# A change to a kernel

A Trainium2 kernel in Tile. Each change is traced through the code before it is run; then its result is given, and at the end why.

## The inputs

From the reference program:

~~~python
D_MODEL = 1024
BATCH = 1
SEQ = 2048
DEPTH = 1
DEC_BATCH = 1
DEC_SEQ = 32
PAST_LEN = 256
CHUNK = 64
BAND_CHUNKS = 8
A_WINDOW = BAND_CHUNKS * CHUNK
N_HEADS_A = 8
HEAD_DIM_A = 64
WIDTH_A = N_HEADS_A * HEAD_DIM_A
REL_CLIP = 256
N_HEADS_B = 4
KEY_DIM_B = 64
VAL_DIM_B = 128
WIDTH_BK = N_HEADS_B * KEY_DIM_B
WIDTH_BV = N_HEADS_B * VAL_DIM_B
GATE_RANK = 16
GATE_TAU = 16.0
GLA_BLOCK = 16
N_MEM = 256
N_HEADS_MEM = 4
HEAD_DIM_MEM = D_MODEL // N_HEADS_MEM
D_FF = -(-(8 * D_MODEL) // (3 * 256)) * 256
MIX_WIDTH = WIDTH_A + WIDTH_BV
IN_SIZES = (WIDTH_A, WIDTH_A, WIDTH_A, WIDTH_BK, WIDTH_BK, WIDTH_BV, GATE_RANK, WIDTH_BV)
IN_OFFSETS = tuple(int(v) for v in np.cumsum(IN_SIZES)[:-1])
IN_WIDTH = sum(IN_SIZES)
EPS = 1e-6
kernel_name = "hybrid_chunkband_gla_stream_step"
_drawn_inputs = setup_inputs
def setup_inputs(seed: int = 0) -> dict:
    key = jax.random.key(seed)
    ks = iter(jax.random.split(key, 40))
    nrm = lambda shape, scale: jax.random.normal(next(ks), shape, jnp.float32) * scale
    gain = lambda shape: 1.0 + nrm(shape, 0.05)
    a_keep = min(A_WINDOW, PAST_LEN)
    L = DEPTH
    return {
        "x_prompt": nrm((BATCH, SEQ, D_MODEL), 1.0),
        "x_sample": nrm((DEC_BATCH, DEC_SEQ, D_MODEL), 1.0),
        "mem_prompt": nrm((BATCH, N_MEM, D_MODEL), 1.0),
        "cache_a_k": nrm((L, DEC_BATCH, a_keep, N_HEADS_A, HEAD_DIM_A), 1.0),
        "cache_a_v": nrm((L, DEC_BATCH, a_keep, N_HEADS_A, HEAD_DIM_A), 1.0),
        "state_gla": nrm((L, DEC_BATCH, N_HEADS_B, KEY_DIM_B, VAL_DIM_B), 1.0),
        "cache_mem_k": nrm((L, DEC_BATCH, N_MEM, N_HEADS_MEM, HEAD_DIM_MEM), 1.0),
        "cache_mem_v": nrm((L, DEC_BATCH, N_MEM, N_HEADS_MEM, HEAD_DIM_MEM), 1.0),
        "g_pre_mix": gain((L, D_MODEL)),
        "w_in": nrm((L, D_MODEL, IN_WIDTH), D_MODEL ** -0.5),
        "rel_bias": nrm((L, N_HEADS_A, 2 * REL_CLIP + 1), 0.2),
        "w_alpha2": nrm((L, GATE_RANK, WIDTH_BK), GATE_RANK ** -0.5),
        "b_alpha": nrm((L, WIDTH_BK), 0.1),
        "g_gla_out": gain((L, WIDTH_BV)),
        "w_o": nrm((L, MIX_WIDTH, D_MODEL), MIX_WIDTH ** -0.5),
        "g_post_mix": gain((L, D_MODEL)),
        "g_pre_mem": gain((L, D_MODEL)),
        "g_mem": gain((L, D_MODEL)),
        "w_mq": nrm((L, D_MODEL, D_MODEL), D_MODEL ** -0.5),
        "w_mk": nrm((L, D_MODEL, D_MODEL), D_MODEL ** -0.5),
        "w_mv": nrm((L, D_MODEL, D_MODEL), D_MODEL ** -0.5),
        "w_mo": nrm((L, D_MODEL, D_MODEL), D_MODEL ** -0.5),
        "g_post_mem": gain((L, D_MODEL)),
        "g_pre_ffn": gain((L, D_MODEL)),
        "w_ffn_gate": nrm((L, D_MODEL, D_FF), D_MODEL ** -0.5),
        "w_ffn_up": nrm((L, D_MODEL, D_FF), D_MODEL ** -0.5),
        "w_ffn_down": nrm((L, D_FF, D_MODEL), D_FF ** -0.5),
        "g_post_ffn": gain((L, D_MODEL)),
    }
def setup_inputs(seed=0):
    import zlib
    import numpy as np
    out = dict(_drawn_inputs(seed))
    spreads = {}
    factors = {}
    for name, (base, spread) in spreads.items():
        noise = np.random.default_rng([zlib.crc32(name.encode()), seed]).standard_normal(out[name].shape)
        drawn = base * np.exp(spread * noise) if base else spread * noise
        out[name] = __import__('jax').numpy.asarray(drawn.astype(out[name].dtype))
    for name, factor in factors.items():
        out[name] = (out[name] * factor).astype(out[name].dtype)
    return out
~~~

## The kernel

This version passes the check below. Parts that the changes do not touch are left out, as marked.

~~~python
from contextlib import contextmanager, ExitStack
from functools import partial
from random import Random
from heapq import heapify, heappop, heappush
import concourse.bass as bass
import concourse.tile as tile
from concourse import mybir
from concourse._compat import with_exitstack
F32 = mybir.dt.float32
F32R = mybir.dt.float32r
AF = mybir.ActivationFunctionType
ALU = mybir.AluOpType
AX = mybir.AxisListType
PSUM = bass.MemoryType.PSUM
SBUF = bass.MemoryType.SB
DRAM = bass.MemoryType.DRAM
P = 128
# ... lines 18 to 20 left out
TS = 32
T = TP + TS
HA = 8
HB = 4
# ... lines 25 to 40 left out
class Order:
# ... lines 42 to 56 left out
    def whole(self):
        at = len(self.block.bb.instructions)
        yield
        self.wholes.append((at, len(self.block.bb.instructions)))
    @contextmanager
    def shifted(self, by):
        at = len(self.block.bb.instructions)
# ... lines 64 to 130 left out
    def _cells(ap):
        shape = list(ap.tensor.shape)
# ... lines 133 to 139 left out
        row = 1
        for s in shape[1:]:
            row *= s
        runs = [ap.offset % row]
# ... lines 144 to 170 left out
        self.mode, self.link, self.back_link, last_pe = [], [], [], None
        self.tiles = []
# ... lines 173 to 184 left out
        for at, ins in enumerate(traced):
# ... lines 186 to 267 left out
        same = [x for x in heap if self.mode[x[1]] == mode]
# ... lines 269 to 311 left out
        wanted, mode, since = None, None, {}
# ... lines 313 to 414 left out
    def queue(self):
# ... lines 416 to 420 left out
        for turn in range(self.PASSES + self.DRAWS + 1):
# ... lines 422 to 429 left out
            whole = max(fin)
# ... lines 431 to 449 left out
def encoder_step(ctx, tc, ins, outs):
    nc = tc.nc
    ACT, DVE, POOL, SP = nc.scalar, nc.vector, nc.gpsimd, nc.sync
    PE = nc.tensor
# ... lines 454 to 457 left out
    issue_order = Order(tc)
# ... lines 459 to 461 left out
    with tc.high_priority(offset=2 * PRI):
# ... lines 463 to 476 left out
        (lo_eng or DVE).tensor_tensor(out=lo, in0=src, in1=hi.bitcast(F32), op=ALU.subtract)
    def split_own(m, on_pool):
        ACT.copy(m[:, 0], m[:, 1].bitcast(F32))
        (POOL if on_pool else DVE).tensor_tensor(out=m[:, 1], in0=m[:, 1].bitcast(F32), in1=m[:, 0].bitcast(F32), op=ALU.subtract)
# ... lines 481 to 484 left out
    def norm_fm(pool, pspool, xs, n, name, tag="dense", direct=False):
# ... lines 486 to 492 left out
        acc = pool.tile([P, n], F32, tag="nacc", name=name + "_acc")
# ... lines 494 to 511 left out
        with tc.high_priority(offset=PRI):
# ... lines 513 to 529 left out
        for (lh, ll), (rh, rl) in parts:
# ... lines 531 to 570 left out
    HK = KT // 2
# ... lines 572 to 574 left out
    def add(eng, out, a, b):
        eng.tensor_tensor(out=out, in0=a, in1=b, op=ALU.add)
# ... lines 577 to 606 left out
        with tc.high_priority(offset=2 * PRI):
# ... lines 608 to 610 left out
    with ExitStack() as ph:
# ... lines 612 to 618 left out
        kp = pool("pk", 1)
        px = pool("ppx", 3, space=PSUM)
        py = pool("ppy", 3, space=PSUM)
        pt = pool("ppt", 2, space=PSUM)
        with tc.high_priority(offset=3 * PRI):
# ... lines 624 to 649 left out
                    rst[c] = nrm.tile([P, 400], F32, tag="rs", name=f"xr{b}_{c}")[:, :h]
# ... lines 651 to 727 left out
        def weights_tm(col, low, name, tail):
            W = 264 if low else 256
# ... lines 730 to 763 left out
        def fm_unit(b, ops, col, name):
# ... lines 765 to 773 left out
            X = px.tile([P, 512], F32, tag="px", name=name + "_X")[:, :h]
            Y = py.tile([P, 512], F32, tag="py", name=name + "_Y")[:, :h]
            Z = py.tile([P, 512], F32, tag="py", name=name + "_Z")[:, :h]
# ... lines 777 to 791 left out
        def tm_unit(b, ops, tail, col, low, dst, name):
            s, h = PB[b]
            W = 264 if low else 256
            nt = h // P
            st = [stage(f"{name}_st{c}")[:, : nt * 2 * W].rearrange("p (t a m) -> p t a m", t=nt, a=2) for c in range(2)]
            bank = lambda p_, tag, nm: [p_.tile([P, 512], F32, tag=tag, name=f"{name}_{nm}{t}")[:, :W] for t in range(nt)]
            def seven():
# ... lines 799 to 804 left out
                X, Y = bank(px, "px", "X"), bank(py, "py", "Y")
# ... lines 806 to 825 left out
                Z = bank(py, "py", "Z")
# ... lines 827 to 837 left out
            def eight():
                w = {}
                with tc.high_priority(offset=PRI):
                    for kh in range(2):
                        for kq in range(2):
                            r = wtile(f"{name}_r{kh}{kq}")[:, : 4 * W].rearrange("p (k a m) -> p k a m", k=2, a=2)
                            SP.dma_start(r, ins["w_tma" if low else "w_tmb"][kq, kh].rearrange("p (k a m) -> p k a m", k=2, a=2))
                            for a in range(2):
                                w[a, kh, kq] = wsplit(r[:, :, a], f"{name}_s{kh}{kq}{a}")
                for c in range(2):
                    banks = [bank(px, "px", f"X{c}"), bank(py, "py", f"Y{c}")]
                    for kh in range(2):
                        for t in range(nt):
                            for a in range(2):
                                mm3(banks[a][t], [((ops[kh, c][0][:, k, t * P : t * P + P], ops[kh, c][1][:, k, t * P : t * P + P]), tuple(x[:, k % 2] for x in w[a, kh, k // 2])) for k in range(HK)], kh == 0, kh == 1)
                    for t in range(nt):
                        for a in range(2):
                            out(ACT.mul, st[c][:, t, a], banks[a][t], r0[:, c, h + t : h + t + 1])
            T = seven() if b else eight()
            lt = kp.tile([16, 800], F32, tag="lt", name=name + "_low") if low else None
# ... lines 858 to 871 left out
            if tail is not None:
                sl = cpp.tile([P, 800], F32, tag="cp", name=name + "_tail")[:32, : 2 * W].rearrange("p (a m) -> p a m", a=2)
                for a in range(2):
                    ACT.copy(sl[:, a], T[a][:32, :W])
# ... lines 876 to 881 left out
            if low:
                lh, ll = (cpp.tile([P, 800], F32R, tag="cp", name=f"{name}_low{i}")[:16, : 2 * h] for i in range(2))
                split(lh, ll, lt[:, : 2 * h])
                for i, part in enumerate((lh, lh, ll)):
                    SP.dma_start(glow[b][16 * i : 16 * i + 16], part.bitcast(F32))
        def queries(b, ops, u):
            st = fm_unit(b, ops, u * 256, f"wqa{b}_{u}")
            n = st.shape[2]
            hi = stage(f"qh{b}_{u}", F32R)[:, : 2 * n].rearrange("p (a n) -> p a n", a=2)
            lo = stage(f"ql{b}_{u}", F32R)[:, : 2 * n].rearrange("p (a n) -> p a n", a=2)
            for a in range(2):
                c = 2 * u + a
                ACT.mul(hi[:, a], st[:, a], -0.125)
                DVE.scalar_tensor_tensor(out=lo[:, a], in0=st[:, a], scalar=-0.125, in1=hi[:, a].bitcast(F32), op0=ALU.mult, op1=ALU.subtract)
                for e in range(2):
                    own = slice(e * 64, e * 64 + 64)
# ... lines 898 to 900 left out
        def keys(b, ops, u):
            st = fm_unit(b, ops, 512 + u * 256, f"wka{b}_{u}")
            n = st.shape[2]
            hi = stage(f"kh{b}_{u}", F32R)[:, : 2 * n].rearrange("p (a n) -> p a n", a=2)
            lo = stage(f"kl{b}_{u}", F32R)[:, : 2 * n].rearrange("p (a n) -> p a n", a=2)
            for a in range(2):
                c = 2 * u + a
                split(hi[:, a], lo[:, a], st[:, a])
                for e in range(2):
                    own, oth = slice(e * 64, e * 64 + 64), slice(64 - e * 64, 128 - e * 64)
# ... lines 911 to 920 left out
        def gates(b, ops, u):
            st = fm_unit(b, ops, 2576 + u * 256, f"wr{b}_{u}")
            for a in range(2):
# ... lines 924 to 928 left out
                DVE.scalar_tensor_tensor(out=st[:, a], in0=st[:, a], scalar=ggla[:, c : c + 1], in1=sg, op0=ALU.mult, op1=ALU.mult)
                SP.dma_start(sgd[b][c * P : (c + 1) * P, :], st[:, a])
        def bias_rows():
# ... lines 932 to 936 left out
            DVE.tensor_scalar(out=rb[:, 1], in0=rb[:, 0], scalar1=rb[:, 0, 0:1], scalar2=-1.0, op0=ALU.subtract, op1=ALU.mult)
            SP.dma_start(biasd, rb[:, 1])
        def bias_copies(h):
            row = biasd[h : h + 1, 256:]
            SP.dma_start(turned_rows[h], bass.AP(tensor=row.tensor, offset=row.offset, ap=[[0, P], [1, 512]]))
        def mem_norm():
# ... lines 943 to 949 left out
            def scale():
# ... lines 951 to 956 left out
                for kh in range(2):
                    for kk in range(HK):
                        k = kh * HK + kk
                        DVE.scalar_tensor_tensor(out=raw[kh][:, kk], in0=raw[kh][:, kk], scalar=gains["g_mem"][:, k : k + 1], in1=r, op0=ALU.mult, op1=ALU.mult)
# ... lines 961 to 963 left out
        with tc.high_priority(offset=2 * PRI):
# ... lines 965 to 988 left out
    DVE.tensor_scalar(out=g16, in0=gains["g_pre_mem"], scalar1=0.0625, scalar2=None, op0=ALU.mult)
    wph = ctx.enter_context(ExitStack())
    wp = wph.enter_context(tc.tile_pool(name="wpool", bufs=4, **RW))
    with ExitStack() as ph:
# ... lines 993 to 998 left out
        kp = pool("ac", 1)
        up = pool("au", 4)
        PRT, RCP = 4, 1
        gp = pool("ag", 1)
        pb = pool("apb", 2, space=PSUM)
        pq = pool("apq", 2, space=PSUM)
        po_ = pool("apo", 1, space=PSUM)
        pm = pool("apm", 2, space=PSUM)
        pd = pool("apd", 1, space=PSUM)
        def xtile(name):
            return xp.tile([P, 1088], F32, tag="xw", name=name)
        def load_mov(src, n, name, order=range(KT), on_pool=True):
            mv = {}
            for k in order:
                mv[k] = mp.tile([P, 2, 544], F32R, tag="mov", name=f"{name}_{k}")
                SP.dma_start(mv[k][:, 1, :n].bitcast(F32), src[k * P : (k + 1) * P])
                split_own(mv[k][:, :, :n], on_pool)
            return mv
        def split_k(ks, kraw):
            for e in range(2):
                own, oth = slice(e * 64, e * 64 + 64), slice(64 - e * 64, 128 - e * 64)
# ... lines 1020 to 1036 stand in the diff
            ws = xp.tile([P, 1088], F32R, tag="xw", name="wal_s")
            split(ws[:17, :256], ws[:17, 256:512], wf[:17, :256])
            for r0, r1, e, at in ((0, 16, 0, 0), (0, 16, 1, 16), (0, 16, 0, 32), (16, 17, 0, 48), (16, 17, 1, 49)):
                SP.dma_start(wal[at : at + r1 - r0].bitcast(F32), ws[r0:r1, e * 256 : e * 256 + 256].bitcast(F32))
        near = kp.tile([P, HA, 384], F32, name="near")
        far = kp.tile([P, 256], F32, name="far")
        POOL.memset(far, 0.0)
        POOL.memset(far[64:128, 0:64], BIG)
        def near_bias(h):
            src = turned_rows[h][0:1, P - 1 :]
            SP.dma_start(near[:, h], bass.AP(tensor=src.tensor, offset=src.offset, ap=[[511, P], [1, 384]]))
            POOL.memset(near[0:64, h, 320:384], BIG)
        def soft_unit(halves, nq, ncol, total, name):
            sb = up.tile([P, 640], F32, tag="sb", name=name + "_sb")
            mn = up.tile([P, 4], F32, tag="mn", name=name + "_mn")
            c0 = 0
            for i, (ps, nb) in enumerate(halves):
                w = ps.shape[1]
                DVE.tensor_tensor_reduce(out=sb[:nq, c0 : c0 + w], in0=ps, in1=nb, scale=1.0, scalar=3.0e38 if i == 0 else mn[:nq, 3:4], op0=ALU.add, op1=ALU.min, accum_out=mn[:nq, 0:1] if i == len(halves) - 1 else mn[:nq, 3:4])
# ... lines 1056 to 1059 left out
        qbs = [kp.tile([P, 4, 256], F32R, name=f"qbuf{i}") for i in range(2)]
        for q in qbs:
            for e in range(2):
                POOL.memset(q[64 - e * 64 : 128 - e * 64, 2 + e].bitcast(F32), 0.0)
        def load_q(t, n, c, name):
# ... lines 1065 to 1068 left out
            for e in range(2):
                own = slice(e * 64, e * 64 + 64)
# ... lines 1071 to 1079 left out
        def inverse(sm, n, name):
            inv = up.tile([P, 2, 64], F32, tag="rec", name=name, bufs=3)
            v = sm[:n]
            ACT.activation(inv[:n], bass.AP(tensor=v.tensor, offset=v.offset, ap=[v.ap[0], [1, 2], [0, 64]]), AF.Ln)
            return inv
        def take(dst, po, invs, n):
# ... lines 1086 to 1090 left out
            DVE.tensor_tensor(out=dst, in0=po[:, :m], in1=rec[:, :m], op=ALU.mult)
# ... lines 1092 to 1103 left out
        def direct(k, src, c0):
            w = src.shape[-1]
# ... lines 1106 to 1108 left out
        def band_group(t0, c):
# ... lines 1110 to 1122 left out
            def unit(tt, e):
# ... lines 1124 to 1130 left out
                def first():
                    m = max(ncol - 384, 0)
                    halves = []
                    for lo, hi in ((0, m), (m, ncol)) if ncol > 512 else ((0, ncol),):
                        ps = pb.tile([P, 512], F32, tag="band", name=f"s{t}_{h}_{lo}")
                        scores(ps[:, : hi - lo], g["q"], g["ks"], e, tt * P, P, k0 + lo, hi - lo)
                        if lo < m:
                            halves.append((ps[:, :m], far[:, 256 - m :]))
                        if hi > m:
                            halves.append((ps[:, m - lo : hi - lo], near[:, h, 384 - (ncol - m) :]))
                    if e == 0:
                        g["sm", tt] = up.tile([P, 2], F32, tag="sums", name=f"sm{t}_{c}")
                    u["pr"] = soft_unit(halves, P, ncol, g["sm", tt][:, e : e + 1], f"u{t}_{h}")
# ... lines 1144 to 1148 left out
                def third():
                    if e and tt:
                        po = po_.tile([P, 512], F32, tag="po", name=f"po{t}_{c}")
                        with issue_order.whole():
# ... lines 1153 to 1164 left out
        def band_sample(c):
            NK = NMEM + TS
            bl, n0 = len(PB) - 1, TP - PB[-1][0]
            g = {}
            def load():
                g["q"] = load_q(TP, TS, c, f"sq_{c}")
# ... lines 1171 to 1174 left out
                SP.dma_start(ks[:, :, NMEM:NK].bitcast(F32), kad[bl][c][:, :, n0 : n0 + TS])
                v = g["v"] = lp.tile([P, 6, P], F32, tag="v", name=f"sv_{c}")
                SP.dma_start(v[:, 0:2], ins["cache_a_v"][0, 0].rearrange("(j p) h d -> p j (h d)", p=P)[:, :, c * P : (c + 1) * P])
                SP.dma_start(v[:TS, 2], vad[bl][n0 : n0 + TS, c * P : (c + 1) * P])
                g["osb"] = lp.tile([P, 256], F32, tag="osb", name=f"so_{c}", bufs=2)
            def unit(e):
                h = 2 * c + e
                u = {}
                def first():
                    ps = pb.tile([P, 512], F32, tag="band", name=f"ss_{h}")
                    scores(ps[:TS, :NK], g["q"], g["ks"], e, 0, TS, 0, NK)
                    if e == 0:
                        g["sm"] = up.tile([P, 2], F32, tag="sums", name=f"ssm_{c}")
                    u["pr"] = soft_unit([(ps[:TS, :NK], near[:TS, h, :NK])], TS, NK, g["sm"][:, e : e + 1], f"su_{h}")
                    if e:
                        g["inv"] = inverse(g["sm"], TS, f"sinv_{c}")
                def second():
                    g["prt", e] = up.tile([P, 5, P], F32, tag="prt", bufs=PRT, name=f"sprt_{h}")
                    transposed(u["pr"], g["prt", e], [(0, P), (P, P), (2 * P, TS)], TS, f"spt_{h}")
                def third():
                    if e:
                        po = po_.tile([P, 512], F32, tag="po", name=f"spo_{c}")
                        values(po, g["v"], [g["prt", x] for x in range(2)], [P, P, TS], TS)
                        take(g["osb"][:, :TS], po, [g["inv"]], TS)
                        if c in last_mv:
                            direct(c, g["osb"][:, :TS], 512)
                        else:
                            SP.dma_start(od[-1][c * P : (c + 1) * P, 512:], g["osb"][:, :TS])
                return first, second, third
            return load, [unit(e) for e in range(2)]
        state = kp.tile([P, 2, 2, P], F32, name="gla_state")
        DVE.memset(state, 0.0)
        state_s = kp.tile([P, 2, 2, P], F32, name="gla_state_s")
# ... lines 1208 to 1210 left out
        def gla_tile(tk, n, st, name):
            (b, lo, hi, _), = pieces(PBLK, tk, tk + n)
            ga = gp.tile([P, P], F32R, tag="ga", name=name + "_ga", bufs=2)
            POOL.memset(ga.bitcast(F32), 1.0)
            SP.dma_start(ga[:48, :n].bitcast(F32), glow[b][:, lo:hi])
            kq = gp.tile([P, 2, 2, P], F32, tag="kq", name=name + "_kq", bufs=2)
            for f in range(2):
                SP.dma_start(kq[:, f, 0, :n], kbd[b][f][:, lo:hi])
                SP.dma_start(kq[:, f, 1, :n], qbd[b][f][:, lo:hi])
            v = gp.tile([P, 512], F32, tag="gv", name=name + "_v", bufs=2)
            SP.dma_start(v[:n], vbd[b][lo:hi])
            sg = gp.tile([P, 4, P], F32, tag="sg", name=name + "_sg", bufs=2)
            SP.dma_start(sg[:, :, :n], sgd[b][:, lo:hi].rearrange("(c p) n -> p c n", p=P))
            (b, lo, hi_, _), = pieces(BLK, tk, tk + n)
            yield
            zps = pm.tile([P, 512], F32, tag="gla", name=name + "_z")
            PE.matmul(zps[:n, :256], lhsT=ga[:, :n], rhs=wal, start=True, stop=True)
            la = gp.tile([P, 2, 256], F32, tag="la", name=name + "_la")
            laR = gp.tile([P, 2, 256], F32R, tag="laR", name=name + "_laR")
            DVE.tensor_scalar(out=la[:n, 0], in0=zps[:n, :256], scalar1=0.0, scalar2=None, op0=ALU.min)
            DVE.scalar_tensor_tensor(out=la[:n, 1], in0=la[:n, 0], scalar=2.0, in1=zps[:n, :256], op0=ALU.mult, op1=ALU.subtract)
# ... lines 1232 to 1234 left out
            if n == P:
                for e, (own, oth) in enumerate(((slice(0, 64), slice(64, 128)), (slice(64, 128), slice(0, 64)))):
# ... lines 1237 to 1240 left out
            yield
            i_suf = 8 if n == P else 2
            l0 = 1 if n == P else 3
            Ws, cqs = [], []
            dec = gp.tile([P, 2], F32, tag="dec", name=name + "_dec", bufs=2)
            for f in range(2):
                W = gp.tile([P, 9, P], F32, tag="W", name=f"{name}_W{f}", bufs=2)
                for i in range(2 if n == P else 1):
                    eps_ = pm.tile([P, 512], F32, tag="gla", name=f"{name}_e{f}{i}")
                    if n == P:
                        ev = eps_.rearrange("p (a b) -> p a b", a=8)
                        PE.matmul(ev, lhsT=laR[:, i, f * P : (f + 1) * P], rhs=tall[:, i], start=True, stop=True)
                        ACT.activation(W[:, i : i + 8, 64 * i : 64 * i + 64], ev, AF.Exp, scale=1.0 / 16.0)
                        if i:
                            yield
                    else:
                        ev = eps_[:, : 8 * n].rearrange("p (a b) -> p a b", a=8)
                        for e in range(2):
                            PE.matmul(ev, lhsT=laR[:n, e, f * P : (f + 1) * P], rhs=tall[:n, 0, :, :n], start=e == 0, stop=e == 1)
                        ACT.activation(W[:, 0:8, :n], ev, AF.Exp, scale=1.0 / 16.0)
                if n == P:
                    POOL.tensor_copy(dec[:, f : f + 1], W[:, 1, P - 1 : P])
                for l in range(l0, 8):
                    h = 64 >> (l - 1)
                    k0 = kq[:, f, 0, :]
                    both = bass.AP(tensor=k0.tensor, offset=k0.offset, ap=[k0.ap[0], [P + h, 2], [2 * h, n // (2 * h)], [1, h]])
                    wl = W[:, l, :n].rearrange("p (b s i) -> p s b i", s=2, i=h)
                    POOL.tensor_tensor(out=wl, in0=wl, in1=both, op=ALU.mult)
                cq = gp.tile([P, P], F32, tag="cq", name=f"{name}_cq{f}", bufs=4)
                if n == P:
                    POOL.tensor_tensor(out=cq[:, :64], in0=W[:, 0, :64], in1=kq[:, f, 1, :64], op=ALU.mult)
                    ACT.mul(cq[:, 64:], W[:, 1, 64:], W[:, 0, 63:64])
                    POOL.tensor_tensor(out=W[:, 8, 64:], in0=W[:, 8, 64:], in1=kq[:, f, 0, 64:], op=ALU.mult)
                    ACT.mul(W[:, 8, :64], W[:, 1, :64], dec[:, f : f + 1])
                    POOL.tensor_tensor(out=dec[:, f : f + 1], in0=dec[:, f : f + 1], in1=W[:, 0, 63:64], op=ALU.mult)
                else:
                    POOL.tensor_tensor(out=cq[:, :n], in0=W[:, 0, :n], in1=kq[:, f, 1, :n], op=ALU.mult)
                    POOL.tensor_tensor(out=W[:, i_suf, :n], in0=W[:, i_suf, :n], in1=kq[:, f, 0, :n], op=ALU.mult)
                    POOL.tensor_copy(dec[:, f : f + 1], W[:, 0, n - 1 : n])
# ... lines 1280 to 1317 stand in the diff
            kd = gp.tile([P, 2, P], F32, tag="kd", name=f"{name}_kd")
            ACT.copy(kd[:n], tps[:n, 0:2])
            yield
            ops_ = pm.tile([P, 4, P], F32, tag="gla", name=f"{name}_o")
# ... lines 1322 to 1328 stand in the diff
            DVE.tensor_reduce(out=sm[:n, 0:4], in_=ob[:n], axis=AX.X, op=ALU.add)
            ACT.activation(sm[:n, 4:8], sm[:n, 0:4], AF.Ln, bias=eps_t[:n], scale=1.0 / P)
            ACT.activation(sm[:n, 4:8], sm[:n, 4:8], AF.Exp, scale=-0.5)
            for h in range(4):
                DVE.tensor_scalar(out=ob[:n, h], in0=ops_[:n, h], scalar1=sm[:n, 4 + h : 5 + h], scalar2=None, op0=ALU.mult)
            yield
            sts = pm.tile([P, 2, P], F32, tag="gla", name=f"{name}_st")
            for f in range(2):
                for e in range(2):
                    h = 2 * f + e
                    rs = slice(e * 64, e * 64 + 64)
                    PE.matmul(sts[rs, f, :], lhsT=kd[:n, f, rs], rhs=v[:n, h * P : (h + 1) * P], start=True, stop=True)
            for f in range(2):
                for e in range(2):
                    rs = slice(e * 64, e * 64 + 64)
                    DVE.scalar_tensor_tensor(out=st[rs, f, e, :], in0=st[rs, f, e, :], scalar=dec[rs, f : f + 1], in1=sts[rs, f, :], op0=ALU.mult, op1=ALU.add)
            yield
            tts = pm.tile([P, 4, P], F32, tag="gla", name=name + "_tt")
            for h in range(4):
                PE.transpose(tts[:, h, :n], ob[:n, h], ident[:n, :n])
            DVE.tensor_tensor(out=sg[:, :, :n], in0=tts[:, :, :n], in1=sg[:, :, :n], op=ALU.mult)
# ... lines 1350 to 1358 left out
        def mm3_steps(ps, parts, size=8):
            seq = [x for (lh, ll), (rh, rl) in parts for x in ((lh, rh), (lh, rl), (ll, rh))]
            for i, (a, b) in enumerate(seq):
                PE.matmul(ps, lhsT=a, rhs=b, start=i == 0, stop=i == len(seq) - 1)
                if i % size == size - 1 and i < len(seq) - 1:
                    yield
        def out_proj(b):
# ... lines 1366 to 1383 left out
            def square(k, name):
                if k == 0:
                    ACT.activation(accs[0][:, 0], ys[0], AF.Square)
                else:
                    sq = sp.tile([P, 544], F32, tag="st", name=f"{name}_{b}_{k}")[:, :n]
                    ACT.activation(sq, ys[k], AF.Square)
                    add(DVE if b == NB - 1 else POOL, accs[0][:, 0], accs[0][:, 0], sq)
            def rstd(name):
                acc, c0 = accs[0], 0
                for ci, cn in enumerate(chunks):
                    ps = (pd if b == NB - 1 else pm).tile([P, 512], F32, tag="dense" if b == NB - 1 else "gla", name=f"{name}_{b}_ps{ci}")
                    PE.matmul(ps[:, :cn], lhsT=ones, rhs=acc[:, 0, c0 : c0 + cn], start=True, stop=True)
                    ACT.activation(acc[:, 1, c0 : c0 + cn], ps[:, :cn], AF.Ln, bias=eps_t, scale=1.0 / D)
                    c0 += cn
                ACT.activation(acc[:, 1], acc[:, 1], AF.Exp, scale=-0.5)
            def chunk_last(m, ci, w):
                c0, cn = (0, 256) if ci == 0 else (256, n - 256)
                ps = (pm if ci else pb).tile([P, 512], F32, tag="gla" if ci else "band", name=f"wops{b}_{m}_{ci}")
# ... lines 1402 to 1414 left out
            def tile_m(m):
                w = load_w(wp, ins["w_o"][0], m * P, P, f"wo{b}_{m}")
                c0 = 0
                for ci, cn in enumerate(chunks):
                    ps = pd.tile([P, 512], F32, tag="dense", name=f"wops{b}_{m}_{ci}")
                    yield from mm3_steps(ps[:, :cn], [(w[k], (mv[k][:, 0, c0 : c0 + cn], mv[k][:, 1, c0 : c0 + cn])) for k in order], 8 if len(chunks) == 1 else 12)
                    (ACT.copy if m % 2 else DVE.tensor_copy)(ys[m][:, c0 : c0 + cn], ps[:, :cn])
                    c0 += cn
                    if ci < len(chunks) - 1:
                        yield
                square(m, "sqa")
            def resid(j):
                acc = accs[0]
                for k in (2 * j, 2 * j + 1):
                    xr = sp.tile([P, 544], F32, tag="hr", name=f"x0r{b}_{k}")[:, :n]
                    SP.dma_start(xr, xt_in[k * P : (k + 1) * P, s : s + n])
                    DVE.scalar_tensor_tensor(out=ys[k], in0=ys[k], scalar=gains["g_post_mix"][:, k : k + 1], in1=acc[:, 1], op0=ALU.mult, op1=ALU.mult)
                    add(DVE if b == NB - 1 else POOL, ys[k], ys[k], xr)
                    SP.dma_start(x1d[b][k * P : (k + 1) * P, :], ys[k])
                    square(k, "sqb")
            def token_rstd():
                acc = accs[0]
                t0, nt = s // P, min(n, 512) // P
                ps = (pd if b == NB - 1 else pm).tile([P, 512], F32, tag="dense" if b == NB - 1 else "gla", name=f"rt_{b}")
                for i in range(nt):
                    PE.matmul(ps[:, i : i + 1], lhsT=acc[:, 0, i * P : (i + 1) * P], rhs=ones[:, 0:1], start=True, stop=True)
                if n > 512:
                    for h in range(4):
                        PE.matmul(ps[h * TS : (h + 1) * TS, nt : nt + 1], lhsT=acc[:, 0, 512:n], rhs=ones[:, 0:1], start=True, stop=True, skip_group_check=True)
# ... lines 1444 to 1448 left out
        def mem_kv():
# ... lines 1450 to 1456 left out
            def side(src, dram, dst, m):
# ... lines 1458 to 1460 left out
                yield from mm3_steps(ps[:, :NMEM], [(w[k], (mv[k][:, 0, :NMEM], mv[k][:, 1, :NMEM])) for k in range(KT)], 12)
# ... lines 1462 to 1466 left out
        def mem_ops():
# ... lines 1468 to 1475 left out
            def keep(dst, ps, name, i):
                f = sp.tile([P, 544], F32, tag="st", name=name)[:, :512]
                (ACT.copy if i else DVE.tensor_copy)(f, ps)
                SP.dma_start(dst, f.rearrange("p (i n) -> p i n", i=dst.shape[1]))
            def keys(h):
                k = head(mkd, h, f"mqk{h}")
                for c in range(2):
                    w = [piece("w_mq_t", 2 * h + j, c, f"wqt{h}_{c}_{j}") for j in range(2)]
                    for i in range(0, 4, 2):
# ... lines 1485 to 1489 left out
                        yield
            def values(h):
                v = head(mvd, h, f"mvo{h}")
                for c in range(2):
                    w = [piece("w_mo", 2 * h + j, c, f"wmo{h}_{c}_{j}") for j in range(2)]
                    for t in range(2):
# ... lines 1496 to 1499 left out
                        yield
            return [partial(keys, h) for h in range(4)], [partial(values, h) for h in range(4)]
        def steps(items):
            for it in items:
                r = it()
                if r is not None:
                    yield from r
# ... lines 1507 to 1523 left out
        tiles = [gla_tile(t * P, P, state, f"g{t}") for t in range(TP // P)]
# ... lines 1525 to 1546 left out
        with tc.high_priority(offset=PRI):
# ... lines 1548 to 1586 left out
    with ExitStack() as ph:
# ... lines 1588 to 1602 left out
        with ExitStack() as p1:
# ... lines 1604 to 1665 left out
                return sm.tile([P, NMEM], F32, tag="ss", name=name, bufs=2)
# ... lines 1667 to 1711 left out
            tiles, late = [], []
# ... lines 1713 to 1736 left out
        def mem_out(b):
# ... lines 1738 to 1753 left out
            def norm(name):
                r = np_.tile([P, 544], F32, tag="rs", name=f"{name}_{b}_r", bufs=1)[:, :n]
                if b >= BYTOK:
                    return norm_rows(name, r)
                acc = np_.tile([P, 544], F32, tag="nacc", name=f"{name}_{b}_acc")[:, :n]
# ... lines 1759 to 1813 left out
    with ExitStack() as ph:
# ... lines 1815 to 1820 left out
        gp = pool("cg", 4)
# ... lines 1822 to 1826 left out
        def stage(name):
            return gp.tile([P, HK, 348], F32, tag="stage", name=name)
# ... lines 1829 to 1874 left out
        def small(pool, tag, name, bufs):
            return pool.tile([P, 348], F32, tag=tag, name=name, bufs=bufs)
        QS = ((0, 1), (1, 1), (0, 0), (1, 0))
        with tc.high_priority(offset=PRI):
            ops = ffn_ops(0, ffn_raw(0))
        silu = []
        with ExitStack() as gs:
# ... lines 1882 to 1886 left out
            def unit(w, m, n, name, dst):
                X, Y, Z = (pd.tile([P, 512], F32, tag="dense", name=f"{name}_{c}")[:, :n] for c in "XYZ")
# ... lines 1889 to 1903 left out
            def gate_up(b, g):
# ... lines 1905 to 1907 left out
                X = unit(unit_w(ins["w_ffn_gate"][0], g, f"wg{b}_{g}", 0), ops, n, f"pg{b}_{g}", sg)
# ... lines 1909 to 1946 left out
        def down_w(i, m):
            row = []
            with tc.high_priority(offset=PRI):
                for c, (g0, g1) in enumerate(GC):
# ... lines 1951 to 1966 left out
                    if turn[0] % 13 == 12:
                        w = mps[6].tile([P, 2, HK, P], F32R, tag="mov", name=f"wd{i}_{m}_{g0}_s")
                    else:
                        w = wtile(turn[0] % 13 % 2, f"wd{i}_{m}_{g0}_s")
# ... lines 1971 to 1975 left out
        def down_u(i, b):
            row = []
            n = CF[b][1]
            with tc.high_priority(offset=PRI):
# ... lines 1980 to 1987 left out
        def square(ci, b, x):
            n = CF[b][1]
            if (ci, b) not in ssqs:
                ssqs[ci, b] = small(sp, "cp", f"ssq{b}_{ci}", 4)[:, :n] if b == LB else ssum[:, 2 * ci + b, :n]
                sqn[ci, b] = 0
                ACT.activation(ssqs[ci, b], x, AF.Square)
            else:
                sqn[ci, b] += 1
                sq = small(sp, "sg", f"sq{b}_{ci}_{sqn[ci, b]}", SGB)[:, :n]
# ... lines 1997 to 2009 left out
        def finish(ci, b, a):
# ... lines 2011 to 2016 left out
            for k in range(KT):
                DVE.scalar_tensor_tensor(out=a[k], in0=a[k], scalar=gains["g_post_ffn"][:, k : k + 1], in1=r, op0=ALU.mult, op1=ALU.mult)
                add(POOL, a[k], a[k], xr[:, k, :n])
# ... lines 2020 to 2034 left out
        def finish_rows(a, xts):
# ... lines 2036 to 2040 left out
            r = small(sp, "cp", "rl", 4)
# ... lines 2042 to 2050 left out
            for i, (t, tn, dst) in enumerate(rw):
                for hh in range(2):
                    xv = xts[i][:tn, hh * 4 : hh * 4 + 4]
                    DVE.scalar_tensor_tensor(out=xv, in0=pst[i, hh][:tn], scalar=r[:tn, i : i + 1], in1=xv, op0=ALU.mult, op1=ALU.add)
                SP.dma_start(outs["y_l"][dst : dst + tn, :].rearrange("t (a b) -> t a b", a=KT), xts[i][:tn])
        slots = {}
        def slot(tag, b, name=None):
            t = gp.tile([P, HK, 348], F32, tag="stage", name=f"y{tag}{b}") if tag == "T" else xa.tile([P, HK, 348], F32, tag="A" if tag == "C" else tag, name=name or f"y{tag}{b}", bufs=3)
# ... lines 2059 to 2106 left out
                    finish(1, b, [slots["B", b][:, k] for k in range(HK)] + [slots["C", b][:, k] for k in range(HK)])
                elif i == 6:
                    a = [slots["d0", b][:, k] for k in range(HK)] + [T_[:, k] for k in range(HK)]
                    if b < LB:
                        finish(0, b, a)
                    else:
                        finish_rows(a, xts)
    issue_order.queue()
_INS = ["cache_a_v", "state_gla", "cache_mem_v",
        "g_pre_mix", "w_alpha2", "b_alpha", "g_gla_out", "w_o", "g_post_mix", "g_pre_mem", "g_mem",
        "w_mq", "w_mk", "w_mv", "w_mo", "g_post_mem", "g_pre_ffn", "w_ffn_gate", "w_ffn_up", "g_post_ffn"]
TL = 346
FM_COLS = (0, 256, 512, 768, 1536, 1792, 2576, 2832)
_OUTS = [("y_t", (D, T - TL)), ("y_l", (TL, D)), ("ak_t", (512, 544)), ("av_t", (544, 512)),
         ("gla_p", (1, 1, 4, 64, 128)), ("mk_t", (D, NMEM)), ("mv_t", (D, NMEM)),
         ("gla_s", (1, 1, 4, 64, 128))]
# ... lines 2123 to 2129 stand in the diff
        h = 64 >> l
        mid = (c // (2 * h)) * (2 * h) + h
# ... lines 2132 to 2146 stand in the diff
    import concourse.tile as _tile
    from concourse import mybir as _mybir
    from concourse.bass_utils import run_bass_kernel_spmd as _run
    nc = _bacc.Bacc("TRN2", target_bir_lowering=False, num_devices=1)
    arrays, ins, outs = {}, {}, {}
    host = {name: _np.ascontiguousarray(inputs[name]) for name in _INS}
    rows = lambda a, n: _np.ascontiguousarray(_np.asarray(a).reshape(n, -1).T)
    host["x_t"] = _np.ascontiguousarray(_np.concatenate([_np.asarray(inputs["x_prompt"])[0], _np.asarray(inputs["x_sample"])[0]]).T)
    host["mem_t"] = rows(inputs["mem_prompt"], NMEM)
    host["cache_k_t"] = rows(inputs["cache_a_k"], NMEM)
    host["cache_mk_t"] = rows(inputs["cache_mem_k"], NMEM)
    w_in = _np.asarray(inputs["w_in"])[0]
    split4 = lambda a, k, m: a.reshape(-1, k, P, 2, m).transpose(0, 2, 1, 3, 4).reshape(-1, P, 2 * k * m)
    host["w_fm"] = _np.ascontiguousarray(_np.stack([split4(w_in[:, c : c + 256], 4, 128) for c in FM_COLS]))
    va, gl = w_in[:, 1024:1536], w_in[:, 2560:2576]
    halves = lambda a, k, m: split4(a, k, m).reshape(2, 2, P, -1).transpose(1, 0, 2, 3)
    host["w_tma"] = _np.ascontiguousarray(halves(_np.concatenate([va[:, :256], gl, va[:, 256:]], axis=1), 2, 264))
    host["w_tmb"] = _np.ascontiguousarray(halves(w_in[:, 2048:2560], 2, 256))
    host["w_mq_t"] = _np.ascontiguousarray(_np.asarray(inputs["w_mq"]).transpose(0, 2, 1))
    host["w_dn"] = _np.ascontiguousarray(_np.asarray(inputs["w_ffn_down"])[0].reshape(NF // 2, 2, P, KT, P).transpose(1, 3, 2, 0, 4).reshape(2, KT, P, NF // 2 * P))
    host["rel_rev"] = _np.ascontiguousarray(_np.asarray(inputs["rel_bias"])[0, :, ::-1])
    host.update(_constants(_np))
    for name, a in host.items():
        arrays[f"in_{name}_dram"] = a
        ins[name] = nc.dram_tensor(f"in_{name}_dram", a.shape, _mybir.dt.from_np(a.dtype), kind="ExternalInput").ap()
    for i, (name, shape) in enumerate(_OUTS):
        outs[name] = nc.dram_tensor(f"out_{i}_dram", shape, F32, kind="ExternalOutput").ap()
# ... lines 2174 to 2178 left out
    ak = _np.ascontiguousarray(o["ak_t"].T).reshape(1, 1, 544, HA, 64)
    av = o["av_t"].reshape(1, 1, 544, HA, 64)
    return (y[None, :TP], y[None, TP:], ak[:, :, :512], av[:, :, :512], o["gla_p"], _np.ascontiguousarray(o["mk_t"].T).reshape(1, 1, NMEM, 4, 256),
            _np.ascontiguousarray(o["mv_t"].T).reshape(1, 1, NMEM, 4, 256), ak[:, :, 512:], av[:, :, 512:], o["gla_s"])
~~~

## The check

Each version is built for the chip and then run in the instruction-level simulator with its race detector on. The run must end, and the outputs must be finite and agree with the reference within bounds. A version can fail by a data race, a semaphore race, a deadlock, NaN or inf, wrong values, a read of memory that it has not written, or a refusal by the build. The simulator fills memory that was never written with NaN and refuses most reads of bytes that still belong to an earlier tile. Tile gives a tile its slot at its first write; tiles of one tag take their slots in the order in which the code first writes them, while other ready work may be reordered; a deadlock over slots is found when the kernel is built. The race detector takes semaphore waits and drains, with what follows from them, as order. Queue order serves between TensorE's matmuls and transposes, except in the row-tile case below; on another engine it does not order a compute instruction's write after an earlier compute instruction's read, whatever the distance. It also counts as data races, when nothing orders them, two engines on one PSUM bank and 32-partition quadrant, reads included; two matmuls from different row tiles of one tiling mode into one bank and quadrant; and two Pool instructions in which different Q7 cores both read or both write the same 16 partitions, the cores being counted from each operand's start partition. A wait on an engine's compute instruction covers its earlier compute instructions. Most reads of SBUF or PSUM bytes last written under another tensor's name are refused, padding included.

## Change 1, to the kernel above

~~~diff
--- before.py
+++ after.py
@@ -1020,17 +1020,20 @@
                 ACT.copy(ks[own, e], kraw[own])
                 DVE.tensor_tensor(out=ks[oth, e], in0=kraw[own], in1=ks[own, e].bitcast(F32), op=ALU.subtract)
         tall = kp.tile([P, 2, 8, 64], F32R, name="tall")
-        gmask = kp.tile([P, 7, 64], F32, name="gmask")
-        at_p = [kp.tile([P, P], F32, name=f"at{h}") for h in range(HB)]
-        for h in range(HB):
-            POOL.memset(at_p[h][64:128, 0:64], 0.0)
+        gmask = kp.tile([P, 448], F32, name="gmask")
+        at_p = kp.tile([P, HB, P], F32, name="at")
+        POOL.memset(at_p[64:128, :, 0:64], 0.0)
+        pick = kp.tile([P, 2], F32, name="pick")
+        POOL.memset(pick, 0.0)
+        for e in range(2):
+            POOL.memset(pick[e * 64 : e * 64 + 64, e : e + 1], 1.0)
         wal = kp.tile([P, 256], F32R, name="wal")
         POOL.memset(wal.bitcast(F32), 0.0)
         def gla_consts():
             tall_f = xtile("tall_f0")
             SP.dma_start(tall_f[:, : 8 * P], ins["c_tall"])
             DVE.tensor_copy(tall, tall_f[:, : 8 * P].rearrange("p (e a b) -> p e a b", e=2, a=8))
-            SP.dma_start(gmask.rearrange("p a b -> p (a b)"), ins["c_mask"])
+            SP.dma_start(gmask, ins["c_mask"])
             wf = xtile("wal_f")
             SP.dma_start(wf[:16, :256], ins["w_alpha2"][0])
             SP.dma_start(wf[16:17, :256], ins["b_alpha"])
@@ -1280,38 +1283,57 @@
                 Ws.append(W)
                 cqs.append(cq)
                 yield
-            for f in range(2):
+            twice = lambda v: bass.AP(tensor=v.tensor, offset=v.offset, ap=[v.ap[0], [0, 2], v.ap[1]])
+            halves = [slice(0, 64), slice(64, 128)]
+            def score(f, banks, at):
                 W = Ws[f]
-                hs = [(2 * f + e, slice(e * 64, e * 64 + 64), pm.tile([P, 8, 64], F32, tag="gla", name=f"{name}_s{2 * f + e}")) for e in range(2)]
-                if n == P:
-                    with issue_order.whole():
-                        for h, rs, sps in hs:
-                            PE.matmul(sps[0:64, 7, :], lhsT=W[rs, 1, 0:64], rhs=W[rs, 1, 64:128], start=True, stop=True)
-                        for li in range(7):
-                            for bk in (slice(0, 64), slice(64, 128)):
-                                for h, rs, sps in hs:
-                                    lh, rh = (W[rs, 2 + li, bk], W[rs, 2 + li, bk]) if li < 6 else (kq[rs, f, 0, bk], kq[rs, f, 1, bk])
-                                    PE.matmul(sps[bk, li, :], lhsT=lh, rhs=rh, start=True, stop=True)
-                else:
-                    for li in range(6):
-                        for h, rs, sps in hs:
-                            lh, rh = (W[rs, 3 + li, :n], W[rs, 3 + li, :n]) if li < 5 else (kq[rs, f, 0, :n], kq[rs, f, 1, :n])
-                            PE.matmul(sps[:n, li, :n], lhsT=lh, rhs=rh, start=True, stop=True)
-                for h, rs, sps in hs:
-                    ms = gp.tile([P, 7, 64], F32, tag="ms", name=f"{name}_ms{h}")
-                    at = at_p[h]
-                    if n == P:
-                        DVE.tensor_copy(at[0:64, 64:128], sps[0:64, 7, :])
-                        DVE.tensor_tensor(out=ms, in0=sps[:, 0:7, :], in1=gmask, op=ALU.mult)
-                        add(POOL, ms[:, 0:3], ms[:, 0:3], ms[:, 3:6])
-                        add(POOL, ms[:, 0], ms[:, 0], ms[:, 1])
-                        add(POOL, ms[:, 2], ms[:, 2], ms[:, 6])
-                        for bk in (slice(0, 64), slice(64, 128)):
-                            add(POOL, at[bk, bk], ms[bk, 0], ms[bk, 2])
-                    else:
-                        DVE.tensor_tensor(out=ms[:n, 0:6, :n], in0=sps[:n, 0:6, :n], in1=gmask[:n, 1:7, :n], op=ALU.mult)
-                        DVE.tensor_reduce(out=at[:n, :n], in_=ms[:n, 0:6, :n].rearrange("p a b -> p b a"), axis=AX.X, op=ALU.add)
-                yield
+                PE.matmul(banks[0][:, at + 224 : at + 226], lhsT=kq[:, f, 0], rhs=pick, start=True, stop=True)
+                for j, bk in enumerate(halves):
+                    for e, rs in enumerate(halves):
+                        PE.matmul(banks[e][bk, at + 192 : at + 224], lhsT=W[rs, 1, 0:64], rhs=W[rs, 1, 64 + 32 * j : 96 + 32 * j], start=True, stop=True)
+                for li in range(6):
+                    for bk in halves:
+                        for e, rs in enumerate(halves):
+                            late = W[rs, 2 + li, bk].rearrange("p (b s i) -> p s b i", s=2, i=32 >> li)[:, 1]
+                            PE.matmul(banks[e][bk, at + li * 32 : at + li * 32 + 32], lhsT=W[rs, 2 + li, bk], rhs=late, start=True, stop=True)
+            def gather(bank, d, at2, i):
+                m = at2.shape[1]
+                s3 = bank[:, : m * 256].rearrange("p (f c) -> p f c", f=m)
+                for j, bk in enumerate(halves):
+                    DVE.tensor_copy(at2[0:64, :, 64 + 32 * j : 96 + 32 * j], s3[bk, :, 192:224])
+                ms = gp.tile([P, 2, 192], F32, tag="ms", name=f"{name}_ms{i}")[:, :m]
+                DVE.tensor_tensor(out=ms, in0=s3[:, :, 0:192], in1=twice(gmask[:, 0:192])[:, :m], op=ALU.mult)
+                acc = gp.tile([P, 2, 64], F32, tag="acc", name=f"{name}_acc{i}")[:, :m]
+                DVE.tensor_tensor(out=acc, in0=twice(gmask[:, 192:256])[:, :m], in1=bass.AP(tensor=d.tensor, offset=d.offset, ap=[d.ap[0], [256, m], [0, 64]]), op=ALU.mult)
+                for li in range(6):
+                    h = 32 >> li
+                    av = acc.rearrange("p f (b s i) -> p f s b i", s=2, i=h)[:, :, 1]
+                    add(POOL, av, av, ms[:, :, li * 32 : li * 32 + 32].rearrange("p f (b i) -> p f b i", i=h))
+                for bk in halves:
+                    POOL.tensor_copy(at2[bk, :, bk], acc[bk])
+            if n == P:
+                for f in range(2):
+                    POOL.tensor_tensor(out=kq[:, f, 0], in0=kq[:, f, 0], in1=kq[:, f, 1], op=ALU.mult)
+                banks = [pm.tile([P, 512], F32, tag="gla", name=f"{name}_s{e}") for e in range(2)]
+                with issue_order.whole():
+                    for f in range(2):
+                        score(f, banks, 256 * f)
+                for e in range(2):
+                    gather(banks[e], banks[0][:, 224 + e : 225 + e], at_p[:, e::2], e)
+                    yield
+            else:
+                banks = [pm.tile([P, 2, 256], F32, tag="gla", name=f"{name}_s{e}") for e in range(2)]
+                for li in range(6):
+                    for f in range(2):
+                        for e, rs in enumerate(halves):
+                            lh, rh = (Ws[f][rs, 3 + li, :n], Ws[f][rs, 3 + li, :n]) if li < 5 else (kq[rs, f, 0, :n], kq[rs, f, 1, :n])
+                            PE.matmul(banks[e][:n, f, li * n : li * n + n], lhsT=lh, rhs=rh, start=True, stop=True)
+                for e in range(2):
+                    ms = gp.tile([P, 2, 192], F32, tag="ms", name=f"{name}_ms{e}")
+                    DVE.tensor_tensor(out=ms[:n], in0=banks[e][:n, :, 0:192], in1=twice(gmask[:n, 256:448]), op=ALU.mult)
+                    for f in range(2):
+                        DVE.tensor_reduce(out=at_p[:n, 2 * f + e, :n], in_=ms[:n, f].rearrange("p (a b) -> p b a", a=6), axis=AX.X, op=ALU.add)
+                    yield
             tps = pm.tile([P, 2, P], F32, tag="gla", name=f"{name}_t")
             for f in range(2):
                 PE.transpose(tps[:n, f, :], Ws[f][:, i_suf, :n], ident)
@@ -1322,7 +1344,7 @@
             for f in range(2):
                 PE.matmul(ops_[:n, 2 * f : 2 * f + 2], lhsT=cqs[f][:, :n], rhs=st[:, f], start=True, stop=False)
                 for h in (2 * f, 2 * f + 1):
-                    PE.matmul(ops_[:n, h], lhsT=at_p[h][:n, :n], rhs=v[:n, h * P : (h + 1) * P], start=False, stop=h % 2 == 1)
+                    PE.matmul(ops_[:n, h], lhsT=at_p[:n, h, :n], rhs=v[:n, h * P : (h + 1) * P], start=False, stop=h % 2 == 1)
             ob = gp.tile([P, 4, P], F32, tag="ob", name=name + "_ob")
             sm = gp.tile([P, 8], F32, tag="sm", name=name + "_sm")
             ACT.activation(ob[:n], ops_[:n], AF.Square)
@@ -2123,7 +2145,9 @@
 def _constants(np):
     i = np.arange(P)
     tall = np.zeros((P, 9, P), np.float32)
-    mask = np.zeros((P, 7, 64), np.float32)
+    mask = np.zeros((P, 448), np.float32)
+    small = mask[:TS, 256:].reshape(TS, 6, TS)
+    j = np.arange(P)[:, None] % 64
     u = i[:, None]
     c = i[None, :]
     for l in range(7):
@@ -2132,15 +2156,19 @@
         second = c >= mid
         tall[:, l + 1, :] = np.where(second, (u >= mid) & (u <= c), (u > c) & (u < mid))
         if l:
-            j, q = u % 64, c[:, :64]
-            mask[:, l - 1, :] = (j // (2 * h) == q // (2 * h)) & (j % (2 * h) < h) & (q % (2 * h) >= h)
-    mask[:, 6, :] = i[:, None] % 64 == i[None, :64]
+            q = c[:, :32]
+            mask[:, 32 * l - 32 : 32 * l] = (j // (2 * h) == q // h) & (j % (2 * h) < h)
+        if l > 1:
+            k, q = u[:TS], c[:, :TS]
+            small[:, l - 2] = (k // (2 * h) == q // (2 * h)) & (k % (2 * h) < h) & (q % (2 * h) >= h)
+    mask[:, 192:256] = j == c[:, :64]
+    small[:, 5] = u[:TS] == c[:, :TS]
     tall[:, 0, :] = u <= c
     tall[:, 8, :] = u > c
     tall = np.stack([tall[a : a + 64, i : i + 8, a : a + 64] for a, i in ((0, 0), (64, 1))], axis=1)
     tall = np.concatenate([tall, tall], axis=0)
     return {"c_ident": np.eye(P, dtype=np.float32),
-            "c_tall": np.ascontiguousarray(tall).reshape(P, -1), "c_mask": mask.reshape(P, -1)}
+            "c_tall": np.ascontiguousarray(tall).reshape(P, -1), "c_mask": mask}
 def kernel(**inputs):
     import numpy as _np
     import concourse.bacc as _bacc
~~~

### Trace

1. Hunks in order.
- Constants: `gmask` becomes [P, 448]. The four `at{h}` tiles become one `at_p` [P, 4, P] with one memset. A new `pick` [P, 2] gets three Pool memsets.
- `gla_consts`: the DMA into `gmask` drops its rearrange.
- Score block: new `score` and `gather`. Two `gla` PSUM tiles now serve both `f`, where there were four. The tag `ms` becomes [P, 2, 192] and a new tag `acc` is [P, 2, 64]. `kq[:, f, 0]` is overwritten in place. The yields move.
- Output matmul: `lhsT=at_p[:n, h, :n]`.
- `_constants`: `mask` becomes [P, 448] with three regions, and `j` is hoisted out of the loop.

2. Is `pick` fully written, and are its writes ordered? `POOL.memset(pick, 0.0)` covers partitions 0-127. The next two cover partitions 0-63 of column 0 and partitions 64-127 of column 1. Counted from its start partition, the third memset has core 0 on partitions 64-79, where the first used core 4. The first and third overlap in bytes, so Tile's write-after-write tracking puts a wait on the first. The second and third share no partitions. The `at_p[64:128, :, 0:64]` memset sits just before, also on partitions 64-127 with shifted cores, but in another tensor. The pair `POOL.memset(far, 0.0)` and `far[64:128, 0:64]` has the same form with overlapping bytes. The result is `pick[p, e] = 1` exactly where `p // 64 == e`.

3. Does the in-place product destroy a value still needed? `kq[:, f, 0] *= kq[:, f, 1]` gives k·q per channel and token. The earlier readers of `kq[:, f, 0]` are `both` in the level loop and `W[:, 8, 64:]`. Both are traced before the product, so Tile orders the write behind them. The later transposes read `Ws[f][:, i_suf, :n]`, not `kq`. The product stands under `if n == P`, so the sample path keeps raw keys.

4. Bank layout for `at` = 0 and 256. Levels fill `at+0..191`, the cross block fills `at+192..223`, and the diagonal fills `at+224..225`, in `banks[0]` only. The highest column is 256+225 = 481, below 512. Every matmul has `start=True, stop=True` on its own columns. The Trainium skill, "PSUM — Partial Sum Buffer", states that such a matmul clears written-bits over the bank but leaves the data. Nothing accumulates here, so earlier columns survive. The diagonal matmul gives `out[token, e] = Σ_p kq[p, token]·pick[p, e]`, the k·q sum of head `2f+e`.

5. Do two row tiles write one bank? The `e=0` operands start at partition 0 and go to `banks[0]`. The `e=1` operands start at partition 64 and go to `banks[1]`. All of these have K=64 and M=64, since `W[rs, 1, 0:64]` is 64 wide. So each bank sees one row tile within that tiling mode. The `pick` matmul has K=128 and M=128, a different tiling mode, and it starts at row 0 like its neighbours in `banks[0]`. The check counts only different row tiles of one mode. In the sample path `banks[e][:n, f, ...]` again pairs bank `e` with row tile `e`, and li=5 ends at column 192.

6. Cross block. `W[rs, 1]` holds keys in columns 0-63 and queries in 64-127 after the l=1 multiply (h=64). For j=0 the queries 64-95 land on partitions 0-63. For j=1 the queries 96-127 land on partitions 64-127. The rows are keys 0-63 both times. The copy `at2[0:64, :, 64+32j : 96+32j] ← s3[bk, :, 192:224]` returns them to key partitions 0-63. For j=1 it reads PSUM from partition 64 and writes SBUF from partition 0, with 64 partitions on each side and quadrant-aligned starts. `split_k` already writes `ks[oth, e]` from `kraw[own]` on VectorE. The Trainium skill does not say that a PSUM source differs in this respect. The operands are legal by partition count and element alignment.

7. Levels against the mask. For li=0, i=32 and b=1, `late` is columns 32-63 of the half, and l=1 gives h=32. The mask is `(j//64 == q//32) & (j%64 < 32)`, that is, keys 0-31. For li=2, h=8 and b=4, compact column q is block q//8, and the mask at l=3 compares `j//16` with `q//8`. For li=5, h=1 and b=32, `late` is the odd columns, and `j//2 == q` with j even. `W[:, 2+li]` was built with `64 >> (l-1)` for l = 2+li, which is `32 >> li`. Mask columns `32l-32 : 32l` equal `li*32` onward. The scatter `av` has shape [P, 2, b, h], three free dims, and column `b·2h + h + i` receives compact column `b·h + i`. The two views agree.

8. Diagonal term. `d = banks[0][:, 224+e : 225+e]` with pattern `[[256, 2], [0, 64]]` reads columns 224+e and 480+e. The step 256 is below the 512-element row, so it stays in the bank. Both columns were written on all 128 partitions by the `pick` matmuls. `in0` is SBUF and `in1` is the only PSUM input. The mask `j == c[:, :64]` places the value at column `p % 64`. This multiply writes all of `acc` before the six adds read it. `at_p[:, e::2]` is heads e and e+2, which is `2f+e` for f = 0, 1.

9. Pool neighbours. The six adds run on partitions 0-127 with native cores. Then come `POOL.tensor_copy(at2[bk, :, bk], acc[bk])` for both halves. The second starts at partition 64, so core 0 reads `acc[64:80]`, which core 4 read and wrote in the adds. It reads `acc[bk]` whole, so it depends on every add, and the wait on the li=5 add covers the earlier ones. The first copy touches partitions 0-63 only, with native cores. The following adds, for e=1, write an `acc` tile first written by VectorE. With one slot, that write waits for the release after both copies. With more slots it is different memory. The `bufs` of `pool("ag", 1)` points to one slot. The next tile's writes to `at2[64:128, :, 64:128]` follow TensorE's read of `at_p`, which itself waited on the copy.

10. Is `at_p` complete before `lhsT=at_p[:n, h, :n]`? The block [0:64, 0:64] and the block [64:128, 64:128] come from the Pool copies. The block [0:64, 64:128] comes from the two VectorE copies, and [64:128, 0:64] from the memset. All are under the name `at`. Columns 226-255 of the banks are never read, since `s3` is sliced to 0:192 and 192:224.

11. Sample path, n=32. `small[:, l-2]` for l = 2..6 has h = 16..1, matching `Ws[f][rs, 3+li]`, and `small[:, 5]` is the identity. `mask[:TS, 256:].reshape(TS, 6, TS)` only splits the contiguous last axis, so it is a view and the writes reach `mask`. Columns 256-447 are 192 = 6×32. The reduce reads `p b a` over six levels into `at_p[:32, h, :32]`.

12. Slots. Tag `gla` has 2 slots, and both `banks` are live together, as the pair `hs` was before. `banks[0]` now lives through the second `gather`, across one `yield`. All matmuls into both banks are traced before that yield. The releasing VectorE reads need only an `ms` or `acc` slot, freed by the Pool work of gather 0, which needs no `gla` tile. Work traced at the yield waits and then proceeds. The custom `Order` queue is left out. Only VectorE reads these banks, and Tile orders those reads after TensorE's matmuls. SBUF use: `ms` shrinks from 1792 to 1536 B, `acc` adds 512 B and `pick` a few bytes.

13. Weighing. No fault is shown in values, coverage, bank use or slots. The riskiest new access is the `pick` matmul sharing `banks[0]` with the 64-row matmuls. It is closed by `lhsT=kq[:, f, 0]` being a full 128-row operand from partition 0, another tiling mode than its neighbours. Next come the shifted-core Pool copy, closed by its full read of `acc[bk]`, and the longer life of `banks[0]`. The version should pass, with a race report or a build refusal as the remaining risks.

Verdict before the run: it passes the check (chance of passing: 72 in 100).

### Result

The version passed the check. It also gave the right result on a Trainium2 chip.

## Why change 1 passed

A near version failed with a data race:

~~~text
PsumBankConflict: PSUM bank conflict (core 0): PE WRITE(g0_s0_6249) and the earlier PE WRITE(g0_s0_6249) both use PSUM bank 6, partitions 0-31, and nothing orders them: the earlier instruction is PE instruction #3810 and engine PE is only synchronized with PE instructions through #3778. PSUM collision: two Tensor Engine matmuls from different row tiles (stationary operands at SBUF partitions 0 and 64, tiling mode 64x64) write the same PSUM bank quadrant (partitions 0-63 and 0-63) without ordering. The PE array runs different row tiles of one tiling mode concurrently; on trn2 this is NRT error 1004 (PSUM_COLLISION) at 4 or more fp32 columns per matmul and silently wrong sums at 1-2 columns.
[cut]
~~~

From that version to this one:

~~~diff
--- before.py
+++ after.py
@@ -1286,29 +1286,28 @@
             twice = lambda v: bass.AP(tensor=v.tensor, offset=v.offset, ap=[v.ap[0], [0, 2], v.ap[1]])
             halves = [slice(0, 64), slice(64, 128)]
-            sps = {}
-            def score(f):
-                W, s3 = Ws[f], sps[f][:, :448].rearrange("p (e c) -> p e c", e=2)
-                PE.matmul(sps[f][:, 448:450], lhsT=kq[:, f, 0], rhs=pick, start=True, stop=True)
+            def score(f, banks, at):
+                W = Ws[f]
+                PE.matmul(banks[0][:, at + 224 : at + 226], lhsT=kq[:, f, 0], rhs=pick, start=True, stop=True)
                 for j, bk in enumerate(halves):
                     for e, rs in enumerate(halves):
-                        PE.matmul(s3[bk, e, 192:224], lhsT=W[rs, 1, 0:64], rhs=W[rs, 1, 64 + 32 * j : 96 + 32 * j], start=True, stop=True)
+                        PE.matmul(banks[e][bk, at + 192 : at + 224], lhsT=W[rs, 1, 0:64], rhs=W[rs, 1, 64 + 32 * j : 96 + 32 * j], start=True, stop=True)
                 for li in range(6):
                     for bk in halves:
                         for e, rs in enumerate(halves):
                             late = W[rs, 2 + li, bk].rearrange("p (b s i) -> p s b i", s=2, i=32 >> li)[:, 1]
-                            PE.matmul(s3[bk, e, li * 32 : li * 32 + 32], lhsT=W[rs, 2 + li, bk], rhs=late, start=True, stop=True)
-            def gather(f):
-                s3, at2 = sps[f][:, :448].rearrange("p (e c) -> p e c", e=2), at_p[:, 2 * f : 2 * f + 2]
+                            PE.matmul(banks[e][bk, at + li * 32 : at + li * 32 + 32], lhsT=W[rs, 2 + li, bk], rhs=late, start=True, stop=True)
+            def gather(bank, d, at2, i):
+                m = at2.shape[1]
+                s3 = bank[:, : m * 256].rearrange("p (f c) -> p f c", f=m)
                 for j, bk in enumerate(halves):
                     DVE.tensor_copy(at2[0:64, :, 64 + 32 * j : 96 + 32 * j], s3[bk, :, 192:224])
-                ms = gp.tile([P, 2, 192], F32, tag="ms", name=f"{name}_ms{f}")
-                DVE.tensor_tensor(out=ms, in0=s3[:, :, 0:192], in1=twice(gmask[:, 0:192]), op=ALU.mult)
-                acc = gp.tile([P, 2, 64], F32, tag="acc", name=f"{name}_acc{f}")
-                d = sps[f][:, 448:450]
-                DVE.tensor_tensor(out=acc, in0=twice(gmask[:, 192:256]), in1=bass.AP(tensor=d.tensor, offset=d.offset, ap=[d.ap[0], [1, 2], [0, 64]]), op=ALU.mult)
+                ms = gp.tile([P, 2, 192], F32, tag="ms", name=f"{name}_ms{i}")[:, :m]
+                DVE.tensor_tensor(out=ms, in0=s3[:, :, 0:192], in1=twice(gmask[:, 0:192])[:, :m], op=ALU.mult)
+                acc = gp.tile([P, 2, 64], F32, tag="acc", name=f"{name}_acc{i}")[:, :m]
+                DVE.tensor_tensor(out=acc, in0=twice(gmask[:, 192:256])[:, :m], in1=bass.AP(tensor=d.tensor, offset=d.offset, ap=[d.ap[0], [256, m], [0, 64]]), op=ALU.mult)
                 for li in range(6):
                     h = 32 >> li
-                    av = acc.rearrange("p e (b s i) -> p e s b i", s=2, i=h)[:, :, 1]
-                    add(POOL, av, av, ms[:, :, li * 32 : li * 32 + 32].rearrange("p e (b i) -> p e b i", i=h))
+                    av = acc.rearrange("p f (b s i) -> p f s b i", s=2, i=h)[:, :, 1]
+                    add(POOL, av, av, ms[:, :, li * 32 : li * 32 + 32].rearrange("p f (b i) -> p f b i", i=h))
                 for bk in halves:
                     POOL.tensor_copy(at2[bk, :, bk], acc[bk])
@@ -1316,24 +1315,23 @@
                 for f in range(2):
                     POOL.tensor_tensor(out=kq[:, f, 0], in0=kq[:, f, 0], in1=kq[:, f, 1], op=ALU.mult)
-                for f in range(2):
-                    sps[f] = pm.tile([P, 512], F32, tag="gla", name=f"{name}_s{f}")
+                banks = [pm.tile([P, 512], F32, tag="gla", name=f"{name}_s{e}") for e in range(2)]
                 with issue_order.whole():
                     for f in range(2):
-                        score(f)
-                for f in range(2):
-                    gather(f)
+                        score(f, banks, 256 * f)
+                for e in range(2):
+                    gather(banks[e], banks[0][:, 224 + e : 225 + e], at_p[:, e::2], e)
                     yield
             else:
-                for f in range(2):
-                    W = Ws[f]
-                    ss = pm.tile([P, 2, 256], F32, tag="gla", name=f"{name}_s{f}")
-                    for li in range(6):
+                banks = [pm.tile([P, 2, 256], F32, tag="gla", name=f"{name}_s{e}") for e in range(2)]
+                for li in range(6):
+                    for f in range(2):
                         for e, rs in enumerate(halves):
-                            lh, rh = (W[rs, 3 + li, :n], W[rs, 3 + li, :n]) if li < 5 else (kq[rs, f, 0, :n], kq[rs, f, 1, :n])
-                            PE.matmul(ss[:n, e, li * n : li * n + n], lhsT=lh, rhs=rh, start=True, stop=True)
-                    ms = gp.tile([P, 2, 192], F32, tag="ms", name=f"{name}_ms{f}")
-                    DVE.tensor_tensor(out=ms[:n], in0=ss[:n, :, 0:192], in1=twice(gmask[:n, 256:448]), op=ALU.mult)
-                    for e in range(2):
-                        DVE.tensor_reduce(out=at_p[:n, 2 * f + e, :n], in_=ms[:n, e].rearrange("p (a b) -> p b a", a=6), axis=AX.X, op=ALU.add)
+                            lh, rh = (Ws[f][rs, 3 + li, :n], Ws[f][rs, 3 + li, :n]) if li < 5 else (kq[rs, f, 0, :n], kq[rs, f, 1, :n])
+                            PE.matmul(banks[e][:n, f, li * n : li * n + n], lhsT=lh, rhs=rh, start=True, stop=True)
+                for e in range(2):
+                    ms = gp.tile([P, 2, 192], F32, tag="ms", name=f"{name}_ms{e}")
+                    DVE.tensor_tensor(out=ms[:n], in0=banks[e][:n, :, 0:192], in1=twice(gmask[:n, 256:448]), op=ALU.mult)
+                    for f in range(2):
+                        DVE.tensor_reduce(out=at_p[:n, 2 * f + e, :n], in_=ms[:n, f].rearrange("p (a b) -> p b a", a=6), axis=AX.X, op=ALU.add)
                     yield
             tps = pm.tile([P, 2, P], F32, tag="gla", name=f"{name}_t")
~~~

The weakest place is the packing of four heads' scores into two `gla` PSUM tiles. The score matmuls take their stationary operand from `W[rs, ...]`, with `rs` starting at partition 0 for `e=0` and at 64 for `e=1`, so they run in two row tiles. The deciding rule comes from the message and from the Trainium skill, "PSUM — Partial Sum Buffer": different row tiles of one tiling mode must not write one bank and quadrant at once, and queue order does not separate them.

The near version allocated `sps[f]` per `f` and wrote `s3[bk, e, 192:224]`. Both `e` then wrote partitions 0-63 of one bank for `bk = slice(0, 64)`. The message names `g0_s0`, stationary operands at partitions 0 and 64, and mode 64x64. The pair is likely the first two cross-block matmuls; at 32 columns each it falls in the error-1004 range.

The passing version writes `banks[e][bk, at + 192 : at + 224]` and separates `f` by column through `score(f, banks, 256 * f)`, so each bank sees one 64-row tile. The original kernel was protected by one `sps` tile per head. The near version's sample path had the same packing in `ss[:n, e, ...]` (failure not run); the passing one uses `banks[e][:n, f, ...]`.

The trace in hindsight. Step 5 decided it by pairing `banks[e]` with row tile `e`; step 13 ranked the `pick` matmul above that risk. Step 9 holds in "It reads `acc[bk]` whole, so it depends on every add": each add writes partitions 0-127. Its "With more slots it is different memory" does not answer the check, whose Pool rule names partitions and not bytes; the printed `pool("ag", 1)` points to one slot, so that case likely does not arise. Step 2's "but in another tensor" leans on the same reading, and only the pass stands behind it. Step 12 rested on the left-out `Order` queue, and step 9 on the left-out `pool` helper for `bufs`. The build, the simulator run and the chip run settle, for these inputs, the PSUM-to-SBUF copy from partition 64 to 0, the `pick` matmul sharing `banks[0]`, and the longer life of `banks[0]`.

To carry over. When a change packs several matmul outputs into one PSUM tile, list the start partition of each matmul's stationary operand. Matmuls from different row tiles of one tiling mode must not write the same bank and quadrant unordered, even at disjoint columns.
